# A change to a kernel

A Trainium2 kernel in raw Bass. Each change is traced through the code before it is run; then its result is given, and at the end why.

## The inputs

From the reference program:

~~~python
D_MODEL = 2048
BATCH = 1
SEQ = 256
DEPTH = 2
CHUNK = 64
EPS = 1e-6
D_POOL = D_MODEL // 2
POOL_WINDOWS = (2, 4, 8, 16)
N_POOL_GROUPS = len(POOL_WINDOWS)
POOL_GROUP = D_POOL // N_POOL_GROUPS
D_CONV = D_MODEL // 2
CONV_K = 31
D_AB_IN = D_POOL + 2 * D_CONV
D_SHORT = D_MODEL
SHORT_K = 3
D_FF = 4 * D_MODEL
N_EVEN = (DEPTH + 1) // 2
N_ODD = DEPTH // 2
DEPTH_2 = 1
N_ATT_HEADS = 8
HEAD_DIM = 128
ATT_WIDTH = N_ATT_HEADS * HEAD_DIM
MOBA_BLOCK = 256
MOBA_TOPK = 3
Q_CHUNK = 128
N_SGU_GROUPS = 8
SGU_GROUP_DIM = 128
SGU_WIDTH = N_SGU_GROUPS * SGU_GROUP_DIM
SGU_CHUNK = 128
IN_SPLITS = (ATT_WIDTH, ATT_WIDTH, ATT_WIDTH, ATT_WIDTH,
             SGU_WIDTH, SGU_WIDTH, SGU_WIDTH,
             D_MODEL, D_MODEL)
IN_WIDTH = 4 * ATT_WIDTH + 3 * SGU_WIDTH + 2 * D_MODEL
NEG_INF = -1e30
_drawn_inputs = setup_inputs
def setup_inputs(seed=0):
    out = dict(first_inputs(seed))
    for name, value in second_inputs(seed + 1).items():
        if name != "x":
            out[name + "_2"] = value
    return out
def setup_inputs(seed=0):
    import zlib
    import numpy as np
    out = dict(_drawn_inputs(seed))
    spreads = {}
    factors = {'ffn_pre_g': 2.84,
     'ffn_post_g': 3.299,
     'conv_ln_g': 4.443,
     'conv_ln_b': 5.141,
     'norm_g_2': 8.0,
     'q_norm_g_2': 30.011,
     'k_norm_g_2': 30.722,
     'sgu_norm_g_2': 27.69,
     'b_spatial_2': 5.959}
    for name, (base, spread) in spreads.items():
        noise = np.random.default_rng([zlib.crc32(name.encode()), seed]).standard_normal(out[name].shape)
        drawn = base * np.exp(spread * noise) if base else spread * noise
        out[name] = __import__('jax').numpy.asarray(drawn.astype(out[name].dtype))
    for name, factor in factors.items():
        out[name] = (out[name] * factor).astype(out[name].dtype)
    return out
~~~

## The kernel

This version passes the check below. Parts that the changes do not touch are left out, as marked.

~~~python
import numpy as np
import concourse.bass as bass
from concourse import mybir
from concourse.alu_op_type import AluOpType as ALU
from collections import namedtuple
from contextlib import ExitStack
F32 = mybir.dt.float32
F32R = mybir.dt.float32r
ACT = mybir.ActivationFunctionType
AXIS = mybir.AxisListType
P = 128
TOK = 256
NT = TOK // P
D = 2048
CH = 512
GK = CH // P
NG = D // CH
# ... lines 18 to 21 left out
D_FF = 4 * D
FF_BLOCK = 1024
NB = D_FF // FF_BLOCK
WINDOWS = (2, 4, 8, 16)
HEADS = 8
HD = 128
HPC = CH // HD
SCALE = float(HD) ** -0.5
GELU_A = 0.044715
GELU_B = 2.0 * (2.0 / np.pi) ** 0.5
W_ATT = HEADS * HD
RAW_SLOTS = 3
SPLIT_SLOTS = 6
HELD = 4
# ... lines 36 to 41 stand in the diff
ROWS = {}
_at = 0
for _name, _n in (("mix_pre0", 16), ("mix_pre1", 16), ("ffn_pre0", 16), ("ffn_pre1", 16), ("pre2", 16),
                  ("pool_scale", 8), ("conv_b", 8), ("ln_g", 8), ("ln_b", 8), ("b_spatial", 8),
# ... lines 46 to 51 left out
COL_CONV = N_ROWS
# ... lines 53 to 61 left out
def up_chunk(layer, b, j):
    return (C_M0, C_M1)[layer] + (j if b == 0 else 2 + 6 * (b - 1) + j)
def down_chunk(layer, b, n):
    return (C_M0, C_M1)[layer] + (44 + n if b == NB - 1 else 2 + 6 * b + 2 + n)
def chunk_table(t):
    table = [None] * N_CHUNKS
    def put(c, w, row0, nk, col0, buf, group0, halves, by_token=False):
        table[c] = Chunk(w, row0, nk, col0, buf, group0, halves, by_token)
    def pre(p):
# ... lines 71 to 80 left out
    for layer in range(2):
        w1, w2 = t["ffn_w1"][layer], t["ffn_w2"][layer]
        for b in range(NB):
            for j in range(2):
                put(up_chunk(layer, b, j), w1, 0, 16, b * FF_BLOCK + j * CH, "A", 0, pre(1 + 2 * layer))
            for n in range(NG):
                put(down_chunk(layer, b, n), w2, b * FF_BLOCK, 8, n * CH, "B", (2 * b) % NG,
                    lambda g, layer=layer, b=b: ("h", layer, b, g - (2 * b) % NG), b == NB - 1 and n == NG - 1)
# ... lines 89 to 131 left out
        if k >= 2 and (k % 2 == 1 or k == last[b]):
            yield b, k // 2
        if k == last[b]:
            yield b, "join"
# ... lines 136 to 142 stand in the diff
    yield from [("rows",)]
    yield from [("vg", q) for q in range(4)]
    for j in two:
        yield from [("win", j, h) for h in two] + [("mix", j, h) for h in two]
    yield from [("ln", tt, h) for tt in two for h in two]
    yield from [("silu", j, h) for j in two for h in two]
    for layer in two:
        yield from pre_fills(1 + 2 * layer)
        yield from [("h", layer, b, j, h) for b in range(NB) for j in two for h in two]
        if layer == 0:
            yield from pre_fills(2)
            for j in range(NG):
                yield from [("cu", j, h) for h in two] + [("bg", j, h) for h in two]
    yield from pre_fills(4)
    yield from [("qk", r, h) for r in range(4) for h in two]
    yield from [("ws", h) for h in two]
    for r in range(8, 14):
        for i in range(8):
            if (r, i) in ((11, 1), (13, 1)):
                yield from [("sgu", (r - 11) // 2, tt) for tt in two]
            if (r, i) == (12, 3):
                yield from [("zb", 0, h) for h in two]
            for task, h in att_tasks(r, i):
                if task == "scores":
                    yield ("sc", h)
                elif task == "turn":
                    yield ("pt", h)
                elif task == "values":
                    yield ("av", h)
                elif task == "out":
                    yield from [("ao", h, half) for half in two]
    yield from [("zb", 1, h) for h in two]
    yield from [("merged", g, h) for g in range(NG) for h in two]
class Signal:
    def __init__(self, sem, keys):
        self.sem, self.at, self.said = sem, {k: n + 1 for n, k in enumerate(keys)}, 0
    def of(self, *key):
        return self.at[key]
# ... lines 181 to 184 left out
def build(nc, t):
    ctx = ExitStack()
    with ctx:
# ... lines 188 to 191 left out
        def signal(name, keys):
            return Signal(semaphore(name), list(keys))
# ... lines 194 to 197 left out
        for first, end in zip(STAGE[:-1], STAGE[1:]):
            rest = first
            if first > 0:
                for half in range(2):
                    SEQ += [(c, 4 * half + i) for c in (first, first + 1) for i in range(4)]
                rest = first + 2
            while rest < end:
                if rest in (6, 10):
                    for half in range(2):
                        SEQ += [(c, 2 * half + i) for c in (rest, rest + 1) for i in range(2)]
                    rest += 2
                else:
                    SEQ += [(rest, i) for i in range(n_steps[rest])]
                    rest += 1
        STEPS = len(SEQ)
# ... lines 213 to 218 stand in the diff
        acc_flat = sbuf("acc", NT * D)
        acc = acc_flat.rearrange("p (t d) -> p t d", t=NT)
        gain_row = sbuf("gain_row", D)
        conv_in_flat = sbuf("conv_in", 8 * (TOK + CONV_K - 1))
        conv_out_flat = sbuf("conv_out", 9 * TOK)
# ... lines 224 to 233 left out
        halves = {}
# ... lines 235 to 251 left out
        tap_slots = [prod_rows, scores_flat[:, 0:2 * TOK]]
        SPAD = SHORT_K - 1
        short_in = conv_in_flat[:, 0:GK * (TOK + SPAD)].rearrange("p (b t) -> p b t", b=GK)
        short_out = conv_out_flat[:, 0:GK * TOK].rearrange("p (b t) -> p b t", b=GK)
        q_T = acc_flat[:, 0:HEADS * TOK].rearrange("p (h t) -> p h t", h=HEADS)
        k_T = acc_flat[:, HEADS * TOK:2 * HEADS * TOK].rearrange("p (h t) -> p h t", h=HEADS)
# ... lines 258 to 263 stand in the diff
        merged = acc
        small_at, small_cols = {}, {}
        def cols(n, *key):
            if key not in small_cols:
                at = sum(small_at.values())
# ... lines 269 to 272 left out
        def par_col(name, k):
            at = (ROWS[name] if name in ROWS else name) + k
# ... lines 275 to 282 left out
        two = range(2)
# ... lines 284 to 286 left out
        def evicted_by(c):
# ... lines 288 to 291 left out
            for layer in two:
                if c in [up_chunk(layer, b, j) for b in range(NB) for j in two] + [down_chunk(layer, 0, n) for n in range(NG)]:
                    return "ACT"
                if c in [down_chunk(layer, b, n) for b in range(1, NB - 1) for n in range(NG)]:
                    return "DVE"
            if c < C_M1:
                return "DVE" if (c - C_L1) % 3 == 1 else "ACT"
            r = c - C_L2
# ... lines 300 to 308 stand in the diff
        sum_made = signal("sum_made", [(p, n, tt) for p in range(4) for n in range(NG) for tt in tiles])
        par_made = signal("par_made", [("first",)] + [("rows", b) for b in range(4)])
        hi_cast = signal("hi_cast", CAST)
        stat_made = signal("stat_made", [(p, tt) for p in range(5) for tt in tiles])
        conv_fed = signal("conv_fed", [("vg", q) for q in range(4)] + [("cu", j, h) for j in range(NG) for h in two])
        POOL_ADDS = list(pool_adds(ACT_TAPS))
# ... lines 315 to 327 left out
        lo_cast = signal("lo_cast", CAST)
        ROOTS = [("pre", 0), ("ln", 0), ("ln", 1)]
        for p in range(4):
            ROOTS += [("post", p, 0), ("post", p, 1), ("pre", p + 1)]
        ROOTS += [("qk", r) for r in range(4)] + [("vb", j) for j in two]
        total_made = signal("total_made", [k for k in ROOTS if k[0] in ("post", "qk", "vb", "ln")])
        mean_made = signal("mean_made", ROOTS)
        acc_made = signal("acc_made", [(p, n, tt) for p in range(4) for n in range(NG) for tt in tiles])
# ... lines 336 to 341 stand in the diff
        aff_made = signal("aff_made", [(j, h) for j in two for h in two])
        silu_made = signal("silu_made", [(j, h) for j in two for h in two])
        short_made = signal("short_made", [(j, k, b) for j in range(NG) for k in range(SHORT_K) for b in range(GK)])
        y_made = signal("y_made", [(j, h) for j in range(NG) for h in two])
        normed = signal("normed", [("qk", r) for r in range(4)] + [("vb", j) for j in two])
# ... lines 347 to 360 left out
        squared = signal("squared", [(l, b, j, tt) for l in two for b in range(NB) for j in two for tt in tiles])
# ... lines 362 to 372 left out
        def aux_done(key):
            kind = key[0]
            if kind == "first":
# ... lines 376 to 382 stand in the diff
            said = {"win": pooled_made, "ln": ln_made, "silu": aff_made, "bg": y_made, "qk": qk_made, "ws": ws_made,
                    "sgu": sgu_made, "sc": masked, "pt": probs_made}
            if kind in said:
                return said[kind].sem, said[kind].of(*key[1:])
# ... lines 387 to 399 left out
        def z_done(key):
            kind, rest = key[0], key[1:]
            if kind == "rows":
# ... lines 403 to 409 stand in the diff
                return aux_filled.sem, aux_filled.of("silu", 1, 1)
            if kind == "qk_tmp":
                return total_made.sem, total_made.of("qk", *rest)
            if kind == "vb_tmp":
                return total_made.sem, total_made.of("vb", *rest)
            if kind == "gelu":
                return gelu_made.sem, gelu_made.of(*rest)
            if kind == "zb_tmp":
                return zb_gated.sem, zb_gated.of(*rest, 1)
            if kind == "ga":
                return dve_took.sem, dve_took.of(C_L2 + 16 + 4 * rest[0], 1)
            return merged_added.sem, merged_added.of(*rest, 1)
        def z_slot(*key):
            return Z_N[key] % Z_SLOTS
# ... lines 424 to 442 left out
        def wait_chunk(e, c, tt):
            if chunks[c].by_token and tt == 0:
                e.wait_ge(tile0_done.sem, tile0_done.of(c))
            else:
                e.wait_ge(step_done, S_END[c])
# ... lines 448 to 455 left out
        LOADED = []
        for n in range(LOADS):
            before = LOADED[n - RAW_SLOTS] if n >= RAW_SLOTS else 0
# ... lines 459 to 461 left out
        def sync_program(e):
            def load_x(g):
                e.dma_start(x[:, :, g * CH:(g + 1) * CH], x_dram[:, :, g * CH:(g + 1) * CH]).then_inc(x_loaded[g], 16)
            def load_weights(n):
# ... lines 466 to 470 left out
                dst = w_raw[:, slot, :].rearrange("p (k c) -> p k c", k=GK)
                pieces = [(col0, CH)] if c >= 4 else [(col0, QUARTER), (col0 + D_POOL, QUARTER)]
                at_col = 0
                for col, width in pieces:
                    src = w[row:row + GK * P, col:col + width].rearrange("(k p) c -> p k c", p=P)
                    e.dma_start(dst[:, :, at_col:at_col + width], src).then_inc(raw_loaded[slot], 16)
                    at_col += width
            def load_gain(p):
                src = (t["mix_post_g"][0], t["ffn_post_g"][0], t["mix_post_g"][1], t["ffn_post_g"][1])[p]
                if p == 0:
                    e.wait_ge(aux_filled.sem, aux_filled.of("win", 1, 1))
# ... lines 482 to 513 left out
                    sem, value = z_free("ws")
# ... lines 515 to 527 left out
        def since(c, i, before):
            return POS[c, i] - S_END[before]
# ... lines 530 to 558 left out
        def step_matmuls(e, c, i, which, done):
# ... lines 560 to 562 left out
            for k in range(STEP_K):
                kt = GK * ch.group0 + i * STEP_K + k
                wh, wl = (v[:, slot, k * CH:(k + 1) * CH] for v in (w_hi, w_lo))
                for tt in which:
                    tok = slice(tt * P, (tt + 1) * P)
# ... lines 568 to 571 left out
                    ins = e.matmul(ps, hi[:, kt, tok], wh, start=False, stop=last)
# ... lines 573 to 592 left out
        def pe_program(e):
            def aux_begin(*key):
                free = aux_free(*key)
# ... lines 596 to 599 left out
            def turn(src, *key):
                for h in two:
                    view = aux_begin(*key, h).rearrange("p (k t) -> p k t", k=2)
                    for k in two:
                        for tt in tiles:
                            f = (2 * h + k) * P
                            ins = e.transpose(view[:, k, tt * P:(tt + 1) * P], src(tt, slice(f, f + P)), ident)
                    ins.then_inc(aux_filled(*key, h), 1)
            def turn_x(p, g):
# ... lines 609 to 613 left out
            def turn_tile(p, g, tt):
                e.wait_ge(x_made.sem, x_made.of(p - 1, g, tt))
                for h in two:
                    b4 = aux_begin("pre", p, g, tt, h)
                    for k in two:
                        f = g * CH + (2 * h + k) * P
                        ins = e.transpose(b4[:, k * P:(k + 1) * P], x[:, tt, f:f + P], ident)
                    ins.then_inc(aux_filled("pre", p, g, tt, h), 1)
# ... lines 622 to 642 left out
            def turn_z(slot, *key):
                turn(lambda tt, f: z[:, slot, tt, f], *key)
# ... lines 645 to 648 left out
            for c, i in matmul_steps(e, 0):
                if c == 0 and i in (0, 2, 4):
                    turn_x(0, 1 + i // 2)
                if (c, i) == (0, 5):
                    e.wait_ge(par_loaded, 16 * 13)
                    b4 = aux_begin("rows")
                    for b, n in enumerate(ROW_BLOCKS):
                        ins = e.transpose(b4[:, b * P:b * P + n], rows[0:n, b * P:(b + 1) * P], ident[0:n, 0:n])
                    ins.then_inc(aux_filled("rows"), 1)
                if 1 <= c <= 4 and i == 2:
# ... lines 659 to 661 left out
                    for k in two:
                        for tt in tiles:
                            ins = e.transpose(view[:, k, tt * P:(tt + 1) * P], z[:, z_slot("v", q), tt, k * P:(k + 1) * P], ident)
                    ins.then_inc(aux_filled("vg", q), 1)
# ... lines 666 to 669 left out
                if (c, i) == (8, 2):
                    e.wait_ge(tap_done.sem, tap_done.of(*DVE_TAPS[-1]))
                    e.wait_ge(tap_added.sem, tap_added.of(*POOL_ADDS[-1]))
                    for tt in tiles:
                        for h in two:
                            b4 = aux_begin("ln", tt, h)
                            for b in range(4):
                                ins = e.transpose(b4[:, b * P:(b + 1) * P], conv_out[:, 4 * h + b, tt * P:(tt + 1) * P], ident)
                            ins.then_inc(aux_filled("ln", tt, h), 1)
                if (c, i) in ((9, 1), (10, 0)):
                    j = c - 9
# ... lines 681 to 687 stand in the diff
                if c == C_L1 + 1 and i in (0, 2):
                    turn_x(2, 2 + i // 2)
                if part == 2 and j < NG and i == 1:
                    e.wait_ge(dve_took.sem, dve_took.of(c - 1, 1))
                    turn_z(z_slot("c", j), "cu", j)
                if part == 0 and 0 < j <= NG and i == 1:
# ... lines 694 to 700 stand in the diff
                if r == 1 and i in (0, 2):
                    turn_x(4, 2 + i // 2)
                for q in range(4):
                    if since(c, i, C_L2 + q) == 3:
                        e.wait_ge(normed.sem, normed.of("qk", q))
                        turn_z(z_slot("qk", q), "qk", q)
                if (r, i) == (5, 3):
                    e.wait_ge(ws_kept.sem, ws_kept.of())
                    raw = z_flat[z_slot("ws")].rearrange("p (g c) -> p g c", g=HEADS)
                    for h in two:
                        b4 = aux_begin("ws", h)
                        for g in range(4):
                            ins = e.transpose(b4[:, g * P:(g + 1) * P], raw[:, 4 * h + g, :], ident)
                        ins.then_inc(aux_filled("ws", h), 1)
                if (r, i) in ((11, 1), (13, 1)):
# ... lines 716 to 718 left out
                    for tt in tiles:
                        b4 = aux_begin("sgu", j, tt)
                        for k in range(HPC):
                            g = HPC * j + k
                            ins = e.matmul(b4[:, k * HD:(k + 1) * HD], ws_T[:, g, :], vg[:, tt, g * HD:(g + 1) * HD],
                                           start=True, stop=True)
                        ins.then_inc(aux_filled("sgu", j, tt), 1)
# ... lines 726 to 737 left out
        def windows(e, aux_begin, j):
# ... lines 739 to 741 left out
            for h in two:
                g = 2 * j + h
                view = aux_begin("win", j, h).rearrange("p (k t) -> p k t", k=2)
                for k in two:
                    f = slice((2 * h + k) * P, (2 * h + k + 1) * P)
                    e.matmul(view[:, k, :], z[:, u, 0, f], band0[:, g, :], start=True, stop=False)
                    ins = e.matmul(view[:, k, P:], z[:, u, 1, f], band1[:, g, :], start=False, stop=True)
                ins.then_inc(aux_filled("win", j, h), 1)
        def mix_pooled(e, aux_begin, j):
            e.wait_ge(pool_w_loaded, 16)
            pooled = z_flat[z_slot("p", j)].rearrange("p (c t) -> p c t", c=GK)
            for h in two:
                g = 2 * j + h
                view = aux_begin("mix", j, h).rearrange("p (k t) -> p k t", k=2)
                e.wait_ge(pooled_made.sem, pooled_made.of(j, h))
                for e_ in two:
                    for k in two:
# ... lines 759 to 774 stand in the diff
                e.wait_ge(qk_made.sem, qk_made.of(3, 1))
                e.matmul(ps[:, 0:TOK], q_T[:, h, P:TOK], k_T[:, h, :], start=True, stop=True)
                e.matmul(ps[:, TOK:3 * P], q_T[:, h, 0:P], k_T[:, h, 0:P], start=True,
                         stop=True).then_inc(aux_filled("sc", h), 1)
            elif task == "turn":
                b4 = aux_begin("pt", h)
                e.wait_ge(exp_made.sem, exp_made.of(h))
                for b in range(3):
                    ins = e.transpose(b4[:, b * P:(b + 1) * P], scores[:, h % 2, b * P:(b + 1) * P], ident)
                ins.then_inc(aux_filled("pt", h), 1)
# ... lines 785 to 796 left out
        def act_program(e):
            at = [0]
            def scaled(c, out, func=ACT.Copy, free=None):
                e.wait_ge(root_made.sem, root_made.of("pre", layer_of(c)))
                if free is not None:
                    sem, value = free
# ... lines 803 to 807 left out
            def to_z(c, func, *key):
                s = z_slot(*key)
                scaled(c, lambda tt: z[:, s, tt, :], func, z_free(*key))
            def hi_scaled(buf, kt, gains, *key):
# ... lines 812 to 814 left out
                e.activation(halves[buf][0][:, kt + 1, :], view[:, 1, :], ACT.Copy, scale=gains[1]).then_inc(hi_cast(*key), 1)
            def hi_x(p, g):
                for h in two:
                    kt = GK * g + 2 * h
                    hi_scaled("A", kt, [par_col(PRE_COL[p], kt + k) for k in two], "pre", p, g, h)
            def hi_tile(p, g, tt):
                for h in two:
                    b4 = aux_bank("pre", p, g, tt, h)
                    e.wait_ge(aux_filled.sem, aux_filled.of("pre", p, g, tt, h))
                    for k in two:
                        kt = GK * g + 2 * h + k
                        ins = e.activation(halves["A"][0][:, kt, tt * P:(tt + 1) * P], b4[:, k * P:(k + 1) * P],
                                           ACT.Copy, scale=par_col(PRE_COL[p], kt))
                    ins.then_inc(hi_cast("pre", p, g, tt, h), 1)
            def hi_plain(buf, group, *key):
                for h in two:
                    view = aux_bank(*key, h).rearrange("p (k t) -> p k t", k=2)
                    kt = GK * group + 2 * h
                    e.wait_ge(aux_filled.sem, aux_filled.of(*key, h))
                    e.activation(halves[buf][0][:, kt:kt + 2, :], view, ACT.Copy).then_inc(hi_cast(*key, h), 1)
            def statistics(p):
                for tt in tiles:
# ... lines 837 to 841 left out
                    e.activation(acc[:, tt, :], x[:, tt, :], ACT.Square,
                                 accum_out=cols(NT, "ss", p)[:, tt:tt + 1]).then_inc(stat_made(p, tt), 1)
            def squares(p, n, tt):
# ... lines 845 to 847 left out
            def copy_acc(c, n):
                for tt in tiles:
                    wait_chunk(e, c, tt)
                    e.activation(acc[:, tt, n * CH:(n + 1) * CH], main_bank(c, tt), ACT.Copy).then_inc(act_took(c, tt), 1)
# ... lines 852 to 861 left out
            def early(p, c, i):
# ... lines 863 to 869 left out
            e.activation(par[:, FIRST_COL:FIRST_COL + 16], aux_bank("first")[:, 0:16], ACT.Copy).then_inc(par_made("first"), 1)
# ... lines 871 to 875 left out
            for c, i in split_steps(e, 0, split_hi, at):
# ... lines 877 to 888 left out
                if (c, i) == (0, 5):
                    e.wait_ge(aux_filled.sem, aux_filled.of("rows"))
                    col = 0
                    for b, n in enumerate(ROW_BLOCKS):
                        e.activation(par[:, col:col + n], aux_bank("rows")[:, b * P:b * P + n],
                                     ACT.Copy).then_inc(par_made("rows", b), 1)
# ... lines 895 to 897 left out
                if 1 <= c <= 4 and i == 2:
# ... lines 899 to 901 left out
                    e.activation(conv_in[:, 2 * q:2 * q + 2, PAD:], aux_bank("vg", q).rearrange("p (k t) -> p k t", k=2),
                                 ACT.Copy).then_inc(conv_fed("vg", q), 1)
                if (c, i) in ((5, 1), (6, 0)):
# ... lines 905 to 908 left out
                    for h in two:
                        e.wait_ge(aux_filled.sem, aux_filled.of("win", j, h))
                        e.activation(pooled[:, 2 * h:2 * h + 2, :], aux_bank("win", j, h).rearrange("p (k t) -> p k t", k=2),
                                     ACT.Copy).then_inc(pooled_made(j, h), 1)
                if (c, i) in ((5, 2), (6, 1)):
                    j = c - 5
                    for h in two:
                        kt = 4 * j + 2 * h
                        hi_scaled("B", kt, [par_col("pool_scale", kt + k) for k in two], "mix", j, h)
                for tap in taps_at(ACT_TAPS, POS[c, i], ACT_TAP_TO):
                    act_tap(e, *tap)
                if (c, i) == (8, 2):
                    act_norm(e, 0)
                    act_norm(e, 1)
# ... lines 923 to 929 stand in the diff
                last = i == n_steps[c] - 1
                if j < NG and last and part == 0:
                    to_z(c, ACT.Copy, "c", j)
                if j < NG and last and part == 2:
                    to_z(c, ACT.Copy, "b", j)
# ... lines 935 to 939 left out
                if part == 2 and j < NG and i == 1:
                    if j == 0:
                        e.wait_ge(set_up.sem, set_up.of("spad"))
                    else:
                        e.wait_ge(short_made.sem, short_made.of(j - 1, SHORT_K - 1, GK - 1))
                    for h in two:
                        e.wait_ge(aux_filled.sem, aux_filled.of("cu", j, h))
                        e.activation(short_in[:, 2 * h:2 * h + 2, SPAD:],
                                     aux_bank("cu", j, h).rearrange("p (k t) -> p k t", k=2),
                                     ACT.Copy).then_inc(conv_fed("cu", j, h), 1)
                if part == 0 and 0 < j <= NG and i == 1:
                    for h in two:
                        kt = GK * (j - 1) + 2 * h
                        e.wait_ge(y_made.sem, y_made.of(j - 1, h))
# ... lines 954 to 960 stand in the diff
                if i == n_steps[c] - 1:
                    if r < 4:
                        to_z(c, ACT.Copy, "qk", r)
                        act_square(e, z[:, z_slot("qk", r), :, :], (act_took.sem, act_took.of(c, 1)), "qk", r)
                    elif r < 6:
                        j = r - 4
                        scaled(c, lambda tt: v_tok[:, tt, j * CH:(j + 1) * CH], ACT.Copy,
                               (gained.sem, gained.of(3, NG - 1, 1)))
# ... lines 969 to 975 stand in the diff
                    elif r in (10, 12):
                        j = (r - 10) // 2
                        act_gelu(e, r, z[:, z_slot("ub", j), :, :], z_free("ub", j))
# ... lines 979 to 986 left out
                for q in range(4):
                    if since(c, i, C_L2 + q) == 3:
                        dst, name = ((q_T, "q_g"), (k_T, "k_g"))[q // 2]
                        for h in two:
                            head = HPC * (q % 2) + 2 * h
                            e.wait_ge(aux_filled.sem, aux_filled.of("qk", q, h))
                            e.activation(dst[:, head:head + 2, :], aux_bank("qk", q, h).rearrange("p (k t) -> p k t", k=2),
                                         ACT.Copy, scale=par_col(name, 0)).then_inc(qk_made(q, h), 1)
                if (r, i) == (5, 3):
                    for h in two:
                        e.wait_ge(aux_filled.sem, aux_filled.of("ws", h))
                        e.activation(ws_flat[:, h * CH:(h + 1) * CH], aux_bank("ws", h), ACT.Copy).then_inc(ws_made(h), 1)
# ... lines 999 to 1009 left out
                for task, h in att_tasks(r, i):
                    if task == "exp":
                        for n, part in enumerate((scores[:, h % 2, TOK:3 * P], scores[:, h % 2, 0:TOK])):
                            e.wait_ge(bias_made.sem, bias_made.of(h))
                            ins = e.activation(part, part, ACT.Exp, bias=cols(2, "bias", h)[:, n:n + 1], scale=SCALE,
                                               accum_out=cols(2, "total", h)[:, n:n + 1])
                        ins.then_inc(exp_made(h), 1)
                    elif task == "turn":
# ... lines 1018 to 1020 left out
                        e.activation(probs_T[:, 0:3 * P], aux_bank("pt", h)[:, 0:3 * P], ACT.Copy).then_inc(probs_made(h), 1)
# ... lines 1022 to 1028 left out
        def act_gate(e, q):
            s = z_slot("v", q)
            e.wait_ge(root_made.sem, root_made.of("pre", 0))
            free = z_free("v", q)
            if free is not None:
                sem, value = free
# ... lines 1035 to 1039 left out
        def act_tap(e, b, k):
            src, w = conv_in[:, b, k:k + TOK], par_col(COL_CONV, 8 * k + b)
# ... lines 1042 to 1048 left out
            else:
# ... lines 1050 to 1053 left out
                ins = e.activation(tap_slots[n % TAP_SLOTS][:, (k % 2) * TOK:(k % 2 + 1) * TOK], src, ACT.Copy, scale=w)
                if k % 2 == 1 or (b, k + 1) not in ACT_TAPS:
                    ins.then_inc(tap_made(*pair), 1)
# ... lines 1057 to 1069 left out
        def act_silu(e, j):
            for h in two:
                a, sig = silu_parts(h)
                e.wait_ge(aff_made.sem, aff_made.of(j, h))
                e.activation(sig, a, ACT.Sigmoid).then_inc(sig_made(j, h), 1)
            for h in two:
# ... lines 1076 to 1082 stand in the diff
                for b in range(NB):
                    for j in two:
                        if c == up_chunk(layer, b, j) and last:
                            to_z(c, ACT.Relu, "h", layer, b, j)
                for n in range(NG):
                    if c == down_chunk(layer, 0, n) and last:
                        copy_acc(c, n)
                    if c == FINISH[p][n] and last:
                        squares(p, n, 0)
                        squares(p, n, 1)
# ... lines 1093 to 1100 stand in the diff
            e.wait_ge(sem, value)
            sem, value = ready
            e.wait_ge(sem, value)
            e.activation(z[:, z_slot(*key), :, :], src, ACT.Square).then_inc(square_made(kind, j), 1)
        def act_sigmoids(e, r, out, free):
            sem, value = free
# ... lines 1107 to 1111 left out
        def act_gelu(e, r, out, free):
            for sem, value in (free, z_free("gelu", r)):
# ... lines 1114 to 1120 left out
        def dve_program(e):
            at = [0]
# ... lines 1123 to 1125 left out
            def lo_scaled(buf, kt, gains, *key):
                hi, lo = halves[buf]
                view = aux_bank(*key).rearrange("p (k t) -> p k t", k=2)
                e.wait_ge(hi_cast.sem, hi_cast.of(*key))
                for k in two:
                    ins = e.scalar_tensor_tensor(lo[:, kt + k, :], view[:, k, :], gains[k], hi[:, kt + k, :].bitcast(F32),
                                                 ALU.mult, ALU.subtract)
                ins.then_inc(lo_cast(*key), 1)
            def lo_x(p, g):
                for h in two:
                    kt = GK * g + 2 * h
                    lo_scaled("A", kt, [par_col(PRE_COL[p], kt + k) for k in two], "pre", p, g, h)
            def lo_tile(p, g, tt):
                hi, lo = halves["A"]
                for h in two:
                    e.wait_ge(hi_cast.sem, hi_cast.of("pre", p, g, tt, h))
                    for k in two:
                        kt, tok = GK * g + 2 * h + k, slice(tt * P, (tt + 1) * P)
                        ins = e.scalar_tensor_tensor(lo[:, kt, tok], aux_bank("pre", p, g, tt, h)[:, k * P:(k + 1) * P],
                                                     par_col(PRE_COL[p], kt), hi[:, kt, tok].bitcast(F32), ALU.mult, ALU.subtract)
                    ins.then_inc(lo_cast("pre", p, g, tt, h), 1)
            def lo_plain(buf, group, *key):
                hi, lo = halves[buf]
                for h in two:
                    kt = GK * group + 2 * h
                    e.wait_ge(hi_cast.sem, hi_cast.of(*key, h))
                    e.tensor_tensor(lo[:, kt:kt + 2, :], aux_bank(*key, h).rearrange("p (k t) -> p k t", k=2),
                                    hi[:, kt:kt + 2, :].bitcast(F32), ALU.subtract).then_inc(lo_cast(*key, h), 1)
# ... lines 1154 to 1156 left out
            def finish(p, n, tt, alone=False):
# ... lines 1158 to 1162 left out
                else:
                    before = 6 + n if p == 0 else down_chunk((p - 1) // 2, NB - 2, n)
                    sem, value = taken(before, tt)
                    e.wait_ge(sem, value)
                    e.tensor_tensor(out, main_bank(c, tt), out, ALU.add).then_inc(acc_made(p, n, tt), 1)
            def settle(p, tt):
                total = cols(1, "posttotal", p, tt)
                e.wait_ge(sum_made.sem, sum_made.of(p, NG - 1, tt))
                e.reduce_sum(total, cols(NT * NG, "post", p)[:, tt * NG:(tt + 1) * NG], axis=AXIS.X).then_inc(
# ... lines 1172 to 1180 left out
            def finish_last(p, n, alone=False):
# ... lines 1182 to 1203 left out
            def early(p, c, i):
# ... lines 1205 to 1214 left out
            for c, i in split_steps(e, 0, split_lo, at):
# ... lines 1216 to 1222 left out
                if (c, i) in ((5, 2), (6, 1)):
                    j = c - 5
                    for h in two:
                        kt = 4 * j + 2 * h
# ... lines 1227 to 1229 left out
                for tap in taps_at(DVE_TAPS, POS[c, i], DVE_TAP_TO):
                    dve_tap(e, *tap)
                if (c, i) == (8, 2):
                    dve_norm(e, mean)
# ... lines 1234 to 1240 stand in the diff
                n = c - C_L1 - 12
                if j < NG and part == 1 and i == n_steps[c] - 1:
                    s = z_slot("c", j)
                    e.wait_ge(act_took.sem, act_took.of(c - 1, 1))
# ... lines 1245 to 1253 left out
                if part == 0 and 0 < j <= NG and i == 1:
                    for h in two:
                        y = short_out[:, 2 * h:2 * h + 2, :]
                        e.wait_ge(aux_filled.sem, aux_filled.of("bg", j - 1, h))
                        e.wait_ge(short_made.sem, short_made.of(j - 1, SHORT_K - 1, GK - 1))
                        e.tensor_tensor(y, aux_bank("bg", j - 1, h).rearrange("p (k t) -> p k t", k=2), y,
                                        ALU.mult).then_inc(y_made(j - 1, h), 1)
                        kt = GK * (j - 1) + 2 * h
                        e.wait_ge(hi_cast.sem, hi_cast.of("bg", j - 1, h))
# ... lines 1263 to 1269 stand in the diff
                if i == n_steps[c] - 1:
                    if r in (6, 7):
                        dve_times(e, r, lambda tt: att[:, tt, (r - 6) * CH:(r - 5) * CH])
                    if r in (11, 13):
                        s = z_slot("zb_tmp", (r - 11) // 2)
# ... lines 1275 to 1293 left out
                if r in (9, 10, 11, 13) and i == 1:
                    out = vg[:, :, (r - 9) * CH:(r - 8) * CH] if r < 11 else z[:, z_slot("ub", (r - 11) // 2), :, :]
                    e.wait_ge(sigmoid_made.sem, sigmoid_made.of("gelu", r - 1))
                    e.tensor_tensor(out, out, z[:, z_slot("gelu", r - 1), :, :], ALU.mult).then_inc(gelu_made(r - 1), 1)
# ... lines 1298 to 1322 left out
        def dve_tap(e, b, k):
# ... lines 1324 to 1335 left out
            src, w, sums = conv_in[:, b, k:k + TOK], par_col(COL_CONV, 8 * k + b), tap_sums[(k - first) % 2]
# ... lines 1337 to 1340 left out
            if k == 0:
                e.tensor_scalar(sums, src, w, par_col("conv_b", b), ALU.mult, ALU.add).then_inc(tap_done(b, k), 1)
            elif k < first + 2:
                e.tensor_scalar(sums, src, w, None, ALU.mult).then_inc(tap_done(b, k), 1)
# ... lines 1345 to 1370 left out
        def dve_silu(e, j):
            for h in two:
                a = silu_parts(h)[0]
                view = aux_bank("silu", j, h).rearrange("p (k t) -> p k t", k=2)
                e.wait_ge(aux_filled.sem, aux_filled.of("silu", j, h))
                if j > 0:
                    e.wait_ge(lo_cast.sem, lo_cast.of("silu", j - 1, h))
                for k in two:
                    b = GK * j + 2 * h + k
                    ins = e.tensor_scalar(a[:, k, :], view[:, k, :], par_col("ln_g", b), par_col("ln_b", b), ALU.mult, ALU.add)
                ins.then_inc(aff_made(j, h), 1)
# ... lines 1382 to 1384 left out
                e.tensor_tensor(a, a, sig, ALU.mult).then_inc(silu_made(j, h), 1)
            for h in two:
                kt = GK * (2 + j) + 2 * h
# ... lines 1388 to 1394 stand in the diff
                    for n in range(NG):
                        for b in range(1, NB - 1):
                            if c == down_chunk(layer, b, n):
                                for tt in tiles:
                                    out = acc[:, tt, n * CH:(n + 1) * CH]
                                    wait_chunk(e, c, tt)
                                    sem, value = taken(down_chunk(layer, b - 1, n), tt)
                                    e.wait_ge(sem, value)
                                    e.tensor_tensor(out, main_bank(c, tt), out, ALU.add).then_inc(dve_took(c, tt), 1)
                        if c == FINISH[p][n]:
                            finish_last(p, n)
# ... lines 1406 to 1416 stand in the diff
                    src, out = short_in[:, b, k:k + TOK], short_out[:, b, :]
                    w = par_col(COL_SHORT, k * (D // P) + GK * j + b)
                    if k == 0:
                        e.tensor_scalar(out, src, w, None, ALU.mult).then_inc(short_made(j, k, b), 1)
                    else:
                        e.wait_ge(short_made.sem, short_made.of(j, k - 1, b))
                        e.scalar_tensor_tensor(out, src, w, out, ALU.mult, ALU.add).then_inc(short_made(j, k, b), 1)
# ... lines 1424 to 1446 left out
        def dve_head_sums(e, mean, kind, j):
            sums = cols(NT * HPC, "headsums", kind, j)
            e.wait_ge(square_made.sem, square_made.of(kind, j))
            e.reduce_sum(sums.rearrange("p (t h) -> p t h", t=NT),
                         z[:, z_slot(kind + "_tmp", j), :, :].rearrange("p t (h c) -> p t h c", h=HPC),
                         axis=AXIS.X).then_inc(total_made(kind, j), 1)
            e.wait_ge(total_made.sem, total_made.of(kind, j))
            mean(sums, HD, kind, j)
        def dve_head_scale(e, src, kind, j):
            factors = cols(NT * HPC, "root", kind, j)
            e.wait_ge(root_made.sem, root_made.of(kind, j))
            for tt in tiles:
                v3 = src[:, tt, :].rearrange("p (h c) -> p h c", h=HPC)
                f3 = factors[:, tt * HPC:(tt + 1) * HPC].unsqueeze(2).to_broadcast([P, HPC, HD])
                ins = e.tensor_tensor(v3, v3, f3, ALU.mult)
            ins.then_inc(normed(kind, j), 1)
        def dve_sgu(e, j):
            u = z_slot("ub", j)
            e.wait_ge(gelu_made.sem, gelu_made.of(10 + 2 * j))
            for tt in tiles:
                b4 = aux_bank("sgu", j, tt)
                e.wait_ge(aux_filled.sem, aux_filled.of("sgu", j, tt))
                for k in range(HPC):
                    o = z[:, u, tt, k * HD:(k + 1) * HD]
                    ins = e.scalar_tensor_tensor(o, b4[:, k * HD:(k + 1) * HD], par_col("b_spatial", HPC * j + k), o,
                                                 ALU.add, ALU.mult)
                ins.then_inc(sgu_made(j, tt), 1)
# ... lines 1474 to 1498 left out
        def pool_program(e):
# ... lines 1500 to 1532 left out
            for g, w in enumerate(WINDOWS):
                for v, width, edge in ((band0[:, g, :], TOK, True), (band1[:, g, :], P, False)):
                    ins = e.memset(v, 1.0 / w)
# ... lines 1536 to 1561 left out
            e.wait_ge(lo_cast.sem, lo_cast.of("silu", 1, 1))
# ... lines 1563 to 1648 left out
~~~

## The check

Each version is built for the chip and then run in the instruction-level simulator with its race detector on. The run must end, and the outputs must be finite and agree with the reference within bounds. A version can fail by a data race, a semaphore race, a deadlock, NaN or inf, wrong values, a read of memory that it has not written, or a refusal by the build. The simulator fills memory that was never written with NaN and refuses most reads of bytes that still belong to an earlier tile.

## Change 1, to the kernel above

~~~diff
--- before.py
+++ after.py
@@ -36,6 +36,7 @@
 AUX_BANKS = 4
 Z_SLOTS = 3
 TAP_SLOTS = 2
+TURN_STEPS = 8
 STEP_K = 2
 AHEAD = 3
 SCRATCH = 1024
@@ -136,7 +137,7 @@
 def pre_fills(p):
     return [("pre", p, g, tt, h) for tt in range(NT) for g in range(2) for h in range(2)] + \
            [("pre", p, g, h) for g in range(2, NG) for h in range(2)]
-def aux_order():
+def turn_order():
     two = range(2)
     yield from [("first",)]
     yield from [("pre", 0, g, h) for g in range(NG) for h in two]
@@ -213,6 +214,13 @@
         POS = {step: s for s, step in enumerate(SEQ)}
         S0 = [POS[c, 0] for c in range(N_CHUNKS)] + [STEPS]
         S_END = [POS[c, n_steps[c] - 1] + 1 for c in range(N_CHUNKS)]
+        TURN_AT = {}
+        for layer in range(2):
+            free = 0
+            for b in range(NB):
+                for j in range(2):
+                    TURN_AT[layer, b, j] = max(free, S_END[up_chunk(layer, b, j)])
+                    free = TURN_AT[layer, b, j] + TURN_STEPS + 1
         STEPS_PER_LOAD = GK // STEP_K
         LOADS = STEPS // STEPS_PER_LOAD
         x = sbuf("x_res", NT * D).rearrange("p (t d) -> p t d", t=NT)
@@ -258,6 +266,7 @@
         v_tok = gain_row.rearrange("p (t c) -> p t c", t=NT)
         att = conv_out_flat[:, 0:NT * W_ATT].rearrange("p (t c) -> p t c", t=NT)
         vg = conv_in_flat[:, 0:NT * W_ATT].rearrange("p (t c) -> p t c", t=NT)
+        h_T = conv_out_flat[:, 0:GK * TOK].rearrange("p (k t) -> p k t", k=GK)
         ws_T = ws_flat.rearrange("p (g c) -> p g c", g=HEADS)
         scores = scores_flat.rearrange("p (s c) -> p s c", s=2)
         probs_T = prod_rows
@@ -300,9 +309,9 @@
             if r < 14:
                 return "DVE" if r in (6, 7, 11, 13) else "ACT"
             return "ACT" if r < 30 and (r - 14) % 4 < 2 else "DVE"
-        aux = list(aux_order())
+        aux = [key for key in turn_order() if key[0] != "h"]
         AUX_N = {k: n for n, k in enumerate(aux)}
-        CAST = [k for k in aux if k[0] in ("pre", "mix", "silu", "h", "bg", "ao", "zb", "merged")]
+        CAST = [k for k in turn_order() if k[0] in ("pre", "mix", "silu", "h", "bg", "ao", "zb", "merged")]
         tile0_done = signal("tile0_done", [(c,) for c in by_token])
         aux_filled = signal("aux_filled", aux)
         act_took = signal("act_took", [(c, tt) for c in range(N_CHUNKS) if evicted_by(c) == "ACT" for tt in tiles])
@@ -336,6 +345,7 @@
         x_made = signal("x_made", [(p, g, tt) for p in range(4) for gs in ((0, 1), (2, 3)) for g, tt in
                                    ([(g, tt) for tt in tiles for g in gs] if 0 in gs else [(g, tt) for g in gs for tt in tiles])])
         tap_done = signal("tap_done", DVE_TAPS)
+        turned = signal("turned", [(l, b, j) for l in two for b in range(NB) for j in two])
         ln_bias = signal("ln_bias", [(tt,) for tt in tiles])
         ln_stats = signal("ln_stats", [(tt, h) for tt in tiles for h in two])
         ln_made = signal("ln_made", [(tt, h) for tt in tiles for h in two])
@@ -376,7 +386,7 @@
                 return par_made.sem, par_made.of("first")
             if kind == "rows":
                 return par_made.sem, par_made.of("rows", 3)
-            if kind in ("pre", "mix", "h", "ao", "zb", "merged"):
+            if kind in ("pre", "mix", "ao", "zb", "merged"):
                 return lo_cast.sem, lo_cast.of(*key)
             if kind in ("vg", "cu"):
                 return conv_fed.sem, conv_fed.of(*key)
@@ -403,7 +413,9 @@
                 return aux_filled.sem, aux_filled.of("rows")
             if kind == "v":
                 return aux_filled.sem, aux_filled.of("vg", *rest)
-            by_pe = {"u": "win", "p": "mix", "c": "cu", "b": "bg", "qk": "qk", "ub": "zb", "h": "h", "ws": "ws"}
+            by_pe = {"u": "win", "p": "mix", "c": "cu", "b": "bg", "qk": "qk", "ub": "zb", "ws": "ws"}
+            if kind == "h":
+                return turned.sem, turned.of(*rest)
             if kind in by_pe:
                 return aux_filled.sem, aux_filled.of(by_pe[kind], *rest, 1)
             if kind == "n":
@@ -681,7 +693,7 @@
                     e.wait_ge(ln_made.sem, ln_made.of(1, j))
                     turn(lambda tt, f: z_flat[z_slot("n", tt)][:, j * CH + f.start:j * CH + f.stop], "silu", j)
             boundary(1)
-            pe_mlp(e, turn_x, turn_z, 0)
+            pe_mlp(e, turn_x, 0)
             boundary(2)
             for c, i in matmul_steps(e, 2):
                 j, part = divmod(c - C_L1, 3)
@@ -694,7 +706,7 @@
                     e.wait_ge(act_took.sem, act_took.of(c - 1, 1))
                     turn_z(z_slot("b", j - 1), "bg", j - 1)
             boundary(3)
-            pe_mlp(e, turn_x, turn_z, 1)
+            pe_mlp(e, turn_x, 1)
             boundary(4)
             for c, i in matmul_steps(e, 4):
                 r = c - C_L2
@@ -759,16 +771,11 @@
                         ins = e.matmul(view[:, e_, :], pool_w[:, g, k, e_ * P:(e_ + 1) * P], pooled[:, 2 * h + k, :],
                                        start=k == 0, stop=k == 1)
                 ins.then_inc(aux_filled("mix", j, h), 1)
-        def pe_mlp(e, turn_x, turn_z, layer):
+        def pe_mlp(e, turn_x, layer):
             p = 1 + 2 * layer
             for c, i in matmul_steps(e, p):
                 if c == up_chunk(layer, 0, 1) and i in (0, 2):
                     turn_x(p, 2 + i // 2)
-                for b in range(NB):
-                    for j in two:
-                        if since(c, i, up_chunk(layer, b, j)) == 1:
-                            e.wait_ge(squared.sem, squared.of(layer, b, j, 1))
-                            turn_z(z_slot("h", layer, b, j), "h", layer, b, j)
         def pe_attention(e, aux_begin, turn, task, h):
             if task == "scores":
                 ps = aux_begin("sc", h)
@@ -923,7 +930,7 @@
                 if (c, i) in ((9, 1), (10, 0)):
                     act_silu(e, c - 9)
             boundary(1)
-            act_mlp(e, at, to_z, hi_plain, copy_acc, squares, early, 0)
+            act_mlp(e, at, to_z, copy_acc, squares, early, 0)
             boundary(2)
             for c, i in split_steps(e, 2, split_hi, at):
                 j, part = divmod(c - C_L1, 3)
@@ -954,7 +961,7 @@
                         e.activation(halves["B"][0][:, kt:kt + 2, :], short_out[:, 2 * h:2 * h + 2, :],
                                      ACT.Copy).then_inc(hi_cast("bg", j - 1, h), 1)
             boundary(3)
-            act_mlp(e, at, to_z, hi_plain, copy_acc, squares, early, 1)
+            act_mlp(e, at, to_z, copy_acc, squares, early, 1)
             boundary(4)
             for c, i in split_steps(e, 4, split_hi, at):
                 r = c - C_L2
@@ -969,7 +976,7 @@
                     elif r < 8:
                         j = r - 6
                         act_sigmoids(e, r, lambda tt: att[:, tt, j * CH:(j + 1) * CH],
-                                     (lo_cast.sem, lo_cast.of("bg", NG - 1, 1)))
+                                     (lo_cast.sem, lo_cast.of("h", 1, NB - 1, 1, 1)))
                     elif r < 10:
                         j = r - 8
                         act_gelu(e, r, vg[:, :, j * CH:(j + 1) * CH], (short_made.sem, short_made.of(NG - 1, SHORT_K - 1, GK - 1)))
@@ -1076,7 +1083,7 @@
                 kt = GK * (2 + j) + 2 * h
                 e.wait_ge(silu_made.sem, silu_made.of(j, h))
                 e.activation(halves["B"][0][:, kt:kt + 2, :], silu_parts(h)[0], ACT.Copy).then_inc(hi_cast("silu", j, h), 1)
-        def act_mlp(e, at, to_z, hi_plain, copy_acc, squares, early, layer):
+        def act_mlp(e, at, to_z, copy_acc, squares, early, layer):
             p = 1 + 2 * layer
             for c, i in split_steps(e, p, split_hi, at):
                 last = i == n_steps[c] - 1
@@ -1093,8 +1100,12 @@
                 early(p, c, i)
                 for b in range(NB):
                     for j in two:
-                        if since(c, i, up_chunk(layer, b, j)) == 1:
-                            hi_plain("B", (2 * b + j) % NG, "h", layer, b, j)
+                        if POS[c, i] == TURN_AT[layer, b, j] + TURN_STEPS:
+                            e.wait_ge(turned.sem, turned.of(layer, b, j))
+                            for h in two:
+                                kt = GK * ((2 * b + j) % NG) + 2 * h
+                                e.activation(halves["B"][0][:, kt:kt + 2, :], h_T[:, 2 * h:2 * h + 2, :],
+                                             ACT.Copy).then_inc(hi_cast("h", layer, b, j, h), 1)
         def act_square(e, src, ready, kind, j):
             key = (kind + "_tmp", j)
             sem, value = z_free(*key)
@@ -1234,7 +1245,7 @@
                 if (c, i) in ((9, 1), (10, 0)):
                     dve_silu(e, c - 9)
             boundary(1)
-            dve_mlp(e, at, lo_plain, finish_last, early, 0)
+            dve_mlp(e, at, finish_last, early, 0)
             boundary(2)
             for c, i in split_steps(e, 2, split_lo, at):
                 j, part = divmod(c - C_L1, 3)
@@ -1263,7 +1274,7 @@
                         e.tensor_tensor(halves["B"][1][:, kt:kt + 2, :], y, halves["B"][0][:, kt:kt + 2, :].bitcast(F32),
                                         ALU.subtract).then_inc(lo_cast("bg", j - 1, h), 1)
             boundary(3, True)
-            dve_mlp(e, at, lo_plain, finish_last, early, 1)
+            dve_mlp(e, at, finish_last, early, 1)
             boundary(4)
             for c, i in split_steps(e, 4, split_lo, at):
                 r = c - C_L2
@@ -1388,7 +1399,22 @@
                 e.wait_ge(hi_cast.sem, hi_cast.of("silu", j, h))
                 e.tensor_tensor(halves["B"][1][:, kt:kt + 2, :], silu_parts(h)[0], halves["B"][0][:, kt:kt + 2, :].bitcast(F32),
                                 ALU.subtract).then_inc(lo_cast("silu", j, h), 1)
-        def dve_mlp(e, at, lo_plain, finish_last, early, layer):
+        def turn_hidden(e, layer, b, j, n):
+            s = z_slot("h", layer, b, j)
+            quarters = [divmod(m, 4) for m in range(16 * n // TURN_STEPS, 16 * (n + 1) // TURN_STEPS)]
+            if n == 0:
+                e.wait_ge(squared.sem, squared.of(layer, b, j, 1))
+                if (b, j) != (0, 0):
+                    before = (b, j - 1) if j > 0 else (b - 1, 1)
+                    e.wait_ge(lo_cast.sem, lo_cast.of("h", layer, *before, 1))
+            for q, r in quarters:
+                tok, feat = slice(32 * q, 32 * q + 32), slice(32 * r, 32 * r + 32)
+                src = z[tok, s, :, :].rearrange("p t (k c) -> p t k c", k=GK)[:, :, :, feat]
+                dst = h_T[feat, :, :].rearrange("p k (t c) -> p t k c", t=NT)[:, :, :, tok]
+                ins = e.transpose(dst, src)
+            if n == TURN_STEPS - 1:
+                ins.then_inc(turned(layer, b, j), 1)
+        def dve_mlp(e, at, finish_last, early, layer):
             p = 1 + 2 * layer
             for c, i in split_steps(e, p, split_lo, at):
                 if i == n_steps[c] - 1:
@@ -1406,11 +1432,18 @@
                 early(p, c, i)
                 for b in range(NB):
                     for j in two:
-                        if since(c, i, up_chunk(layer, b, j)) == 1:
-                            lo_plain("B", (2 * b + j) % NG, "h", layer, b, j)
+                        n = POS[c, i] - TURN_AT[layer, b, j]
+                        if 0 <= n < TURN_STEPS:
+                            turn_hidden(e, layer, b, j, n)
+                        if n == TURN_STEPS:
+                            for h in two:
+                                kt = GK * ((2 * b + j) % NG) + 2 * h
+                                e.wait_ge(hi_cast.sem, hi_cast.of("h", layer, b, j, h))
+                                e.tensor_tensor(halves["B"][1][:, kt:kt + 2, :], h_T[:, 2 * h:2 * h + 2, :],
+                                                halves["B"][0][:, kt:kt + 2, :].bitcast(F32),
+                                                ALU.subtract).then_inc(lo_cast("h", layer, b, j, h), 1)
         def short_conv(e, j):
-            if j > 0:
-                e.wait_ge(lo_cast.sem, lo_cast.of("bg", j - 1, 1))
+            e.wait_ge(lo_cast.sem, lo_cast.of("bg", j - 1, 1) if j > 0 else lo_cast.of("h", 0, NB - 1, 1, 1))
             e.wait_ge(conv_fed.sem, conv_fed.of("cu", j, 1))
             for k in range(SHORT_K):
                 for b in range(GK):
~~~

### Trace

1. Inventory of the diff, in order.
 - `TURN_STEPS = 8`. `aux_order` becomes `turn_order`.
 - `TURN_AT` gives each (layer, b, j) a start step.
 - `h_T` is a view of `conv_out_flat[:, 0:1024]`.
 - `aux` loses the "h" keys, while `CAST` keeps them.
 - New signal `turned`.
 - `aux_done` drops "h", and `z_done` for "h" returns `turned`.
 - `pe_mlp` loses the hidden transposes.
 - `act_mlp` casts hi from `h_T`.
 - The guard of `att` becomes `lo_cast` of ("h",1,7,1,1).
 - `turn_hidden` transposes on the Vector engine.
 - `dve_mlp` calls it and makes lo.
 - `short_conv` gains a wait for j = 0.

2. Schedule, relative to the layer's first step. Up chunks have 16/2 = 8 steps, down chunks 8/2 = 4. The first two chunks are interleaved by halves, so `S_END` is 12 and 16.
 - (0,0): turns at 12..19, cast at 20.
 - (0,1): max(21,16) = 21, cast at 29.
 - (1,0): ends at 24, turns from 30, cast at 38.
 - (1,1): turns from 39, cast at 47.
 - b=2: up chunks occupy 48..63, so turns start at 56 and 65, casts at 64 and 73.
 - b=7: up chunks occupy 208..223, turns start at 216 and 225, casts at 224 and 233.

 Every turn fits inside the 256 steps of the stage. `free = 0` for layer 1 does no harm, because `S_END` there is larger.

3. Do the casts arrive before the matmuls that need them? Down b=0 begins at 32 and its last cast is at 29. Down b=1 begins at 64 against 47. Down b=7 begins at 240 against 233. No down chunk needs a cast that the Vector engine issues at a later step.

4. Is there a cycle among engines? At step 20 the Vector engine waits for `hi_cast`. ScalarE at step 20 waits for `turned`, incremented by the Vector engine at step 19. Evictions by ScalarE up to step 20 need PE steps up to 20, whose weight splits are at that position or earlier. The bodies of `split_steps` are left out, but the loop positions themselves close no cycle. At step 12 `squared` needs the relu that ScalarE issues at step 11, after PE step 11.

5. Increment order. `CAST` lists pre(1), then h by b and j, then pre(2). Groups 2 and 3 of pre(1) are turned at (up(0,1), 0) and (…, 2), positions 4 and 6, before the first h cast at 20. Pre(2) needs sums of the last down chunks, after 240, while the last h cast is at 233. The order holds for `hi_cast` and `lo_cast`. `turned` follows b, j.

6. The transposes. For n = 0, `quarters` is m = 0, 1; for n = 3, m = 6, 7; for n = 7, m = 14, 15. All 16 pairs (q, r) occur once. `src` is [32, 2, 4, 32], with steps 512, 128, 1. `dst` is the same shape, with steps 128, 256, 1. Each 32-column run is one block, so h_T[32r+f, k, 128t+32q+c] = z[32q+c, t, 128k+32r+f]. The removed PE version placed feature (2h+k)*128+f in the same place, and the casts use `h_T[:, 2h:2h+2, :]` with the same kt. The Trainium skill says Vector transposes work on 32×32 blocks, SBUF to SBUF, which is what each instruction does. Both sides lie in SBUF and start at quadrant boundaries. There is one tensor input, so the two-input hang does not apply.

7. Does the Vector engine's lo subtraction read its own transposes stale? The Trainium skill says a same-engine read-after-write needs a wait. Lo waits for `hi_cast`, ScalarE's hi waited for `turned`, and the last transpose increments it on a strict FIFO engine. That chain closes the question.

8. Overwriting `h_T` for the next pair: `turn_hidden` at n = 0 waits for `lo_cast` of the pair before, and that lo followed both readers' hi. For (0,0) the wait is absent. In layer 1 the earlier readers of these bytes are the bg casts. PE waited for their lo in stage 2 before the step that gives `step_done` for up(1,0,0); relu waited on that, and `squared` follows relu. In layer 0 the same path covers the silu casts, and the "ln" transposes precede the silu fills on PE.

9. Other tenants of `conv_out_flat`. `short_out` is the same 1024 columns. `short_conv(0)` now waits for lo of ("h",0,7,1,1), which covers both readers. `att` is first written at r = 6 under the lo of ("h",1,7,1,1); the bg value it replaces is lower on the same semaphore. The homes of the scratch for squares and finishing products are in left-out lines; nothing printed puts them in `conv_out`.

10. Buffer B. Casts of b = 2 overwrite groups 0 and 1, read by down b = 0 at 32..47. Formerly the PE fill ordered this. Now ScalarE itself waited for `step_done` of up(2,0), step 56, before the relu, so those matmuls are complete. For b = 7, down b = 5 ends at 208, before up b = 7. Lo waits on hi.

11. z slots. A relu into a slot waits for `turned` three keys back: h(1,1) at step 31 needs turned(0,0) from step 19; h(2,0) at 55 needs (0,1) from 28. The first stage-2 writes wait on the final turns, which also lie behind.

12. PSUM aux banks: removing "h" from both the PE calls and `aux` leaves the rotation by four consistent. Each fill after the "ln" ones still waits for the key four before. `hi_plain` and `lo_plain` remain for ao, zb and merged. PE no longer waits for `squared`, but matmuls on h still wait for lo through the `halves` key, whose wait is in left-out lines and unchanged. One semaphore is added, and no SBUF is added.

13. Weighing. No certain fault emerges. The riskiest new access is the Vector write of `h_T` over `conv_out`, closed by `lo_cast` of the pair before, and on the far side by the new `short_conv` wait. What remains open is an unseen user of `conv_out` during the MLP stages, or a builder limit on a 4-byte, four-dimensional Vector transpose. The forecast is a pass.

Verdict before the run: it passes the check (chance of passing: 77 in 100).

### Result

The version passed the check.

## Why change 1 passed

A near version deadlocked:

~~~text
DeadlockException: Deadlock detected!
simulate(): machine quiescent with 31 timeline(s) still parked — deadlock:
  core 0 I-11090: parked on SemWait { wait: SyncWait { sync_type: semaphore, id: 104, ant_name: Some("lo_made"), wait_mode: sem_ge_imm, wait_value: Some(101), wait_reg: None }, receive_overhead_ns: 12 }
  core 0 I-1722: parked on SemWait { wait: SyncWait { sync_type: semaphore, id: 142, ant_name: Some("turned"), wait_mode: sem_ge_imm, wait_value: Some(1), wait_reg: None }, receive_overhead_ns: 8 }
[cut]
~~~

From that version to this one:

~~~diff
--- before.py
+++ after.py
@@ -215,4 +215,11 @@
         S0 = [POS[c, 0] for c in range(N_CHUNKS)] + [STEPS]
         S_END = [POS[c, n_steps[c] - 1] + 1 for c in range(N_CHUNKS)]
+        TURN_AT = {}
+        for layer in range(2):
+            free = 0
+            for b in range(NB):
+                for j in range(2):
+                    TURN_AT[layer, b, j] = max(free, S_END[up_chunk(layer, b, j)])
+                    free = TURN_AT[layer, b, j] + TURN_STEPS + 1
         STEPS_PER_LOAD = GK // STEP_K
         LOADS = STEPS // STEPS_PER_LOAD
@@ -1094,5 +1101,5 @@
                 for b in range(NB):
                     for j in two:
-                        if since(c, i, up_chunk(layer, b, j)) == TURN_STEPS:
+                        if POS[c, i] == TURN_AT[layer, b, j] + TURN_STEPS:
                             e.wait_ge(turned.sem, turned.of(layer, b, j))
                             for h in two:
@@ -1426,5 +1433,5 @@
                 for b in range(NB):
                     for j in two:
-                        n = since(c, i, up_chunk(layer, b, j))
+                        n = POS[c, i] - TURN_AT[layer, b, j]
                         if 0 <= n < TURN_STEPS:
                             turn_hidden(e, layer, b, j, n)
~~~

The easiest place to break is the first pair of up chunks, which run interleaved by halves. Counted from the start of a layer, `S_END` is 12 for (0,0) and 16 for (0,1). The first part of a pair's turn waits for `lo_cast.of("h", layer, *before, 1)`, and the Vector engine itself issues that increment at `n == TURN_STEPS` of the pair before, step 20.

`TURN_AT[layer, b, j] = max(free, S_END[up_chunk(layer, b, j)])`, with `free` set to 12 + 8 + 1 = 21, starts (0,1) at 21, after that increment.

The near version used `since(c, i, up_chunk(layer, b, j))`. There (0,1) started at step 16, while parts 4 to 7 of (0,0) and its lo cast, steps 16 to 20, were not all issued. An in-order engine then waited for its own later instruction. The last part of (0,0), at step 19, never ran, so `turned` stayed 0. The message shows a wait for `turned` at 1: by the code, the hi cast of (0,0) on ScalarE. The wait for `lo_made` at 101 is likely TensorE starved of weight halves that the Vector engine makes; its lines are left out. Later pairs within a layer end at least 8 steps apart and would not have met this; the first two of layer 1 end 4 apart again. The rule, that a wait may not precede its own engine's increment, follows from the code and the in-order queue.

The trace in hindsight. The forecast was right. Step 2 decides it: recounted, the turns start at 12, 21, 30 and 39 and the casts fall at 20, 29, 38 and 47, so every `lo_cast` wait comes after its increment in Vector order. Step 8 quotes that wait but does not set 21 against 20, and step 4 tests only waits of one engine on another, so the self-wait is closed by the numbers without being named. Steps 4, 8, 9 and 12 lean on left-out lines: the split loops, the place of the silu parts, the scratch buffers, the wait on `halves`. The pass settles for the checker both doubts of step 13, another user of `conv_out` and a limit on the four-dimensional transpose. It settles neither for the chip.

To carry over. When work on one in-order engine is spread over loop steps and begins with a wait for that engine's own earlier result, compute the step of each wait and each increment, first where the chunks are interleaved and end closer together than the work lasts.
